# A change to a kernel

A Trainium2 kernel in Tile. Each change is traced through the code before it is run; then its result is given, and at the end why.

## The inputs

From the reference program:

~~~python
D_MODEL = 1024
BATCH = 1
SEQ = 1024
DEPTH = 2
N_MIXERS = 2
N_HEADS = 16
HEAD_DIM = D_MODEL // N_HEADS
CONV_WIDTH = 3
BRANCHES = ((128, 1), (512, 4), (2048, 16))
NUM_BUCKETS = 32
MAX_DISTANCE = 2048
D_FF = ((8 * D_MODEL // 3 + 255) // 256) * 256
EPS = 1e-6
NEG_INF = -1e30
kernel_name = "hybrid_shortconv_dilated_attn_swiglu"
_drawn_inputs = setup_inputs
def setup_inputs(seed: int = 0) -> dict:
    key = jax.random.key(seed)
    ks = jax.random.split(key, 14)
    n_conv = (DEPTH + 1) // 2
    n_attn = DEPTH // 2
    f32 = jnp.float32
    nrm = lambda k, shape, scale: jax.random.normal(k, shape, f32) * scale
    return {
        "x": nrm(ks[0], (BATCH, SEQ, D_MODEL), 1.0),
        "mix_norm": 1.0 + nrm(ks[1], (DEPTH, D_MODEL), 0.05),
        "ffn_norm": 1.0 + nrm(ks[2], (DEPTH, D_MODEL), 0.05),
        "final_norm": 1.0 + nrm(ks[3], (D_MODEL,), 0.05),
        "conv_w_in": nrm(ks[4], (n_conv, D_MODEL, 3 * D_MODEL), D_MODEL ** -0.5),
        "conv_kernel": nrm(ks[5], (n_conv, CONV_WIDTH, D_MODEL), CONV_WIDTH ** -0.5),
        "conv_w_out": nrm(ks[6], (n_conv, D_MODEL, D_MODEL), D_MODEL ** -0.5),
        "attn_w_qkv": nrm(ks[7], (n_attn, D_MODEL, 3 * D_MODEL), D_MODEL ** -0.5),
        "attn_w_out": nrm(ks[8], (n_attn, D_MODEL, D_MODEL), D_MODEL ** -0.5),
        "rel_bias": nrm(ks[9], (NUM_BUCKETS, N_HEADS), 0.2),
        "ffn_w_gate": nrm(ks[10], (DEPTH, D_MODEL, D_FF), D_MODEL ** -0.5),
        "ffn_w_up": nrm(ks[11], (DEPTH, D_MODEL, D_FF), D_MODEL ** -0.5),
        "ffn_w_down": nrm(ks[12], (DEPTH, D_FF, D_MODEL), D_FF ** -0.5),
    }
def setup_inputs(seed=0):
    import zlib
    import numpy as np
    out = dict(_drawn_inputs(seed))
    spreads = {}
    factors = {'rel_bias': 3.245}
    for name, (base, spread) in spreads.items():
        noise = np.random.default_rng([zlib.crc32(name.encode()), seed]).standard_normal(out[name].shape)
        drawn = base * np.exp(spread * noise) if base else spread * noise
        out[name] = __import__('jax').numpy.asarray(drawn.astype(out[name].dtype))
    for name, factor in factors.items():
        out[name] = (out[name] * factor).astype(out[name].dtype)
    return out
~~~

## The kernel

This version passes the check below. Parts that the changes do not touch are left out, as marked.

~~~python
import math
from itertools import chain
from contextlib import ExitStack
import numpy as np
import concourse.bass as bass
import concourse.tile as tile
from concourse import bass_isa, mybir
from concourse._compat import with_exitstack
F32 = mybir.dt.float32
F32R = mybir.dt.float32r
AF = mybir.ActivationFunctionType
ALU = mybir.AluOpType
PSUM = bass.MemoryType.PSUM
DRAM = bass.MemoryType.DRAM
S = 1024
D = 1024
DF = 2816
H = 16
KT = D // 128
FT = DF // 128
HALF = 512
NPAIR = H // 2
# ... lines 23 to 26 left out
WINOGRAD = (1, 2, 6, 5, 7, 3, 4)
DEEP, DEEPER = (2, 4), 10
WARM = 10
def paired(pairs, chunk, tiles):
    order = [f for c in range(0, pairs, chunk) for a in range(2) for f in range(2 * c + a, 2 * (c + chunk), 2)]
# ... lines 32 to 43 stand in the diff
N1, N2 = A1 * E1, A2 * E2
L1 = 15 * A1 + 16
L2 = 3 * A2 + 64
G0 = N1
G3 = G0 + N2
# ... lines 49 to 70 left out
def view(t, off, dims):
    return bass.AP(tensor=t.tensor, offset=t.offset + off, ap=[t.ap[0]] + [list(d) for d in dims])
@with_exitstack
def trunk(ctx: ExitStack, tc: tile.TileContext, x, gains_in, cwi, ck, cwo, wqkv, wo, relb,
# ... lines 75 to 79 left out
    dram = ctx.enter_context(tc.tile_pool(name="dram", bufs=1, space=DRAM))
    ctx.enter_context(tc.manual_schedule())
    def page(name, dt=F32):
        return pages.tile([128, 1024], dt, name=name, tag="page", bufs=PAGES)
    scope = {}
    def half_page(name, dt=F32):
        return scope["pool"].tile([128, 512], dt, name=name, tag="half", bufs=scope["halves"])
    def bank():
        return psum.tile([128, 512], F32, name="bank", tag="bank")
    def half(h):
        return slice(h * HALF, (h + 1) * HALF)
# ... lines 91 to 98 left out
    def split(src, dst=None, eng=nc.vector):
        w = src.shape[1]
        if dst is None:
            if w <= HALF:
                t = page("w", F32R)
                dst = t[:, :w], t[:, HALF:HALF + w]
            else:
                dst = page("w_hi", F32R)[:, :w], page("w_lo", F32R)[:, :w]
        hi, lo = dst
        nc.scalar.activation(hi, src, AF.Copy)
        eng.tensor_tensor(out=lo, in0=src, in1=hi, op=ALU.subtract)
        return hi, lo
    raw_src, raw_tile, raw_state = [], {}, [0]
    ops, made, op_state = [], {}, [0, 0]
# ... lines 113 to 119 left out
    def get_raw(i, ahead=2):
        load_raw(i + ahead)
        return raw_tile[i]
    def ensure(upto):
        while op_state[0] < min(upto + 1, len(ops)):
            key = ops[op_state[0] + 1][0] if op_state[0] + 1 < len(ops) else None
            if key in sums_of:
                sums_of.pop(key)()
            made[op_state[0]] = ops[op_state[0]][1]()
            op_state[0] += 1
    def take(key, ahead=1):
# ... lines 131 to 135 left out
    def add_slab(key, src):
        i = len(raw_src)
        raw_src.append(src)
        ops.append((key, lambda: split(get_raw(i)[:, :src.shape[1]])))
    def add_pair(u, rows, w, eng, upto, low=()):
# ... lines 141 to 158 left out
        def part(m):
# ... lines 160 to 167 left out
    def add_deep(unit, key, u, rows, upto):
# ... lines 169 to 183 left out
        def part(i):
# ... lines 185 to 189 left out
        def early(op):
# ... lines 191 to 201 left out
    def unit_order(nu, conv):
        order = [(0, 1), (1, 1), (0, 2), (1, 2), (2, 1), (2, 2), (3, 1)]
        if conv:
            order += [(3, 2), (4, 1), (4, 2)] + [(u, m) for m in (6, 7, 5, 4) for u in (0, 1)]
            order += [(2, 6), (0, 3), (2, 7), (1, 3), (2, 5), (3, 6), (2, 4), (3, 5), (3, 7), (2, 3), (3, 4), (3, 3)]
        else:
            order += [(3, 2)] + [(u, m) for m in (6, 7, 4, 5) for u in (0, 1)]
            order += [(2, 6), (0, 3), (1, 3), (2, 5), (2, 7)]
            order += [(3, 6), (2, 4), (2, 3), (3, 5), (3, 7), (4, 1), (3, 4), (3, 3)]
            for u in range(4, nu, 2):
                order += [(u, 6), (u, 5), (u, 7), (u + 1, 1), (u, 3), (u + 1, 6), (u + 1, 5), (u + 1, 7)]
                deep = [(u + 1, DEEPER + i) for i in DEEP_ORDER]
                order += deep[:4] + [(u + 1, 3), deep[4]] + [(u + 2, 1)] * (u + 2 < nu) + deep[5:]
            return order
        for u in range(4, nu - 1):
            order += [(u, 6), (u, 5), (u, 7), (u + 1, 1), (u + 1, 2), (u, 4), (u, 3)]
# ... lines 218 to 233 stand in the diff
                ahead.update({m: 6 if u < 5 else 2 * u + 6 for m in (1, 2)})
            elif u < 4:
                a = ((2, 5), (3, 7), (4, 7), (4, 9))[u]
                ahead = {m: a[m > 2] for m in WINOGRAD}
                if u == 2:
                    ahead[6] = 6
                if u < 2:
                    ahead = ({1: 2, 2: 3, 6: 4, 7: 5, 4: 5, 5: 5, 3: 5}, {1: 3, 2: 4, 6: 5, 7: 5, 4: 6, 5: 6, 3: 7})[u]
            elif u % 2:
                ahead = {m: 2 * u + 1 for m in WINOGRAD}
            else:
                ahead = {m: 2 * u + a for m, a in {1: 0 if u > 4 else 3, 6: 1, 5: 2, 7: 3, 3: 3}.items()}
            units.append(add_pair((key, u), [base + r for r in rows], HALF,
# ... lines 247 to 257 stand in the diff
            for n in range(0, KT, 4):
                r = len(raw_src)
                raw_src.extend(w[n + b][:, cols] for b in range(4))
                two = [add_pair((key, c, n + b), (r + b, r + b + 1), chunk * 128,
                                nc.vector,
                                lambda m, r=r: r + (3, 3, 6, 6, 4, 4, 5)[m - 1],
                                (1, 2, 6) if key == CONV and n == 0 else ()) for b in (0, 2)]
                ops.extend(t[m] for m in WINOGRAD for t in two)
        if key == CONV:
            for n in range(KT):
                add_slab(("co", 0, n), w[n][:, :CO * 128])
        for n in range(KT):
            add_slab(last + (n,), w[n][:, CO * 128 if key == CONV else pairs * 256:])
    def add_ffn(i):
        add_units(i, FT, lambda u, n: (wg, wu)[u % 2][i][u - u % 2 + n])
        add_down(i, wd[i], FFN_PAIRS, FFN_CHUNK, ("d", i))
# ... lines 274 to 285 stand in the diff
    add_ffn(1)
    def product(w, ks, acts, banks):
        whi, wlo = w
        n = len(ks)
        for i, k in enumerate(ks):
            ahi, alo = acts[k]
            a = slice(i * 128, (i + 1) * 128)
            first, last = i == 0, i == n - 1
            for (c0, c1), b in banks.items():
                s = slice(c0, c1)
                b = b[:, :c1 - c0]
                nc.tensor.matmul(b, whi[:, a], ahi[:, s], start=first, stop=False)
                nc.tensor.matmul(b, whi[:, a], alo[:, s], start=False, stop=False)
                nc.tensor.matmul(b, wlo[:, a], ahi[:, s], start=False, stop=last)
            yield
    def run(*gens):
        for _ in zip(*gens):
            pass
        for g in gens:
            for _ in g:
                pass
    HALVES = ((0, HALF), (HALF, S))
# ... lines 308 to 313 left out
    X = [None] * KT
    class Norm:
        def __init__(self, gi):
            self.g = gi
            self.h = {}
            self.acc = self.rstd = None
            self.put_off = None
        def flush(self):
            if self.put_off:
                self.put_off()
            self.put_off = None
        def gain(self, k):
            return gains[:, self.g, k:k + 1]
        def square(self, k, c0=0, c1=S, eng=nc.vector):
            s = slice(c0, c1)
            if self.acc is None:
                self.acc = page("acc")
                self.rstd = page("rstd")
            acc = self.acc
            if k == 0:
                nc.scalar.activation(acc[:, s], X[k][:, s], AF.Square)
                self.flush()
                return
            sq = page("sq")
            nc.scalar.activation(sq[:, s], X[k][:, s], AF.Square)
            self.flush()
            self.put_off = lambda: eng.tensor_tensor(out=acc[:, s], in0=acc[:, s], in1=sq[:, s], op=ALU.add)
        def add(self, k):
            hi, lo = page("h_hi", F32R), page("h_lo", F32R)
            nc.scalar.activation(hi, X[k], AF.Identity, scale=self.gain(k))
            nc.vector.scalar_tensor_tensor(lo, X[k], self.gain(k), hi, op0=ALU.mult, op1=ALU.subtract)
            self.h[k] = (hi, lo)
            self.square(k)
        def chained(self, k, c0, c1, late):
# ... lines 348 to 353 left out
            to = half_page("sq") if k > 1 else self.odd if k else acc
            nc.scalar.activation(to, X[k][:, s], AF.Square)
            add = lambda t: nc.vector.tensor_tensor(out=acc, in0=acc, in1=t, op=ALU.add)
# ... lines 357 to 368 left out
            elif k < KT - 1:
                add = lambda t: nc.vector.tensor_tensor(out=self.rest, in0=self.rest, in1=t, op=ALU.add)
# ... lines 371 to 373 left out
        def stats(self, c0, c1):
# ... lines 375 to 401 left out
    def bias_tables():
# ... lines 403 to 411 left out
        for oh, (c0, c1) in zip(ohs, cols):
            w, g = c1 - c0, int(c0 >= G0)
            b = bank()
            nc.tensor.matmul(b[:H, :w], rel, oh[:NBUCKET + 1, :w], start=True, stop=True)
            nc.vector.tensor_copy(t[g][:H, c0 - g * G0:c1 - g * G0], b[:H, :w])
        c0 = N2 - 1 - (3 * A2 + 31 + 63)
        b2, b3 = t[1][:H, c0:c0 + 64], t[1][:H, N2:N2 + 64]
        d, m = half_page("d"), half_page("m")
        d, m = d[:H, :64], m[:H, :64]
        nc.vector.tensor_tensor(out=m, in0=b2, in1=b3, op=ALU.max)
        nc.vector.tensor_tensor(out=d, in0=b2, in1=b3, op=ALU.min)
        nc.vector.tensor_tensor(out=d, in0=d, in1=m, op=ALU.subtract)
        nc.scalar.activation(d, d, AF.Exp)
        nc.scalar.activation(d, d, AF.Ln, bias=1.0)
        nc.vector.tensor_tensor(out=b2, in0=m, in1=d, op=ALU.add)
        nc.gpsimd.dma_start(tables[:, 0:G0], t[0][:H, :G0])
# ... lines 428 to 434 stand in the diff
                          for q in range(pairs) for m in range(1, 8)}
            self.plain = {f: dram.tile([128, S], F32, name=f"plain_{key}_{f}") for f in range(2 * pairs, tiles)}
            self.st, self.quads, self.hid, self.deep = {}, {}, {}, {}
            self.banks = set()
            self.ahead, self.now = 2, 0
            self.slow = ((0, chunk - 1),)
        def page(self, m, k):
            p = page("b", F32R)
            self.b[m][k] = p[:, :HALF], p[:, HALF:]
            return self.b[m][k]
        def hi(self, m, k, t, eng=nc.vector):
            hi, lo = self.page(m, k)
            nc.scalar.activation(hi, t, AF.Copy)
            return lambda: eng.tensor_tensor(out=lo, in0=t, in1=hi, op=ALU.subtract)
        def mm(self, u, m, b, start=False, ahead=None):
            hi, lo = take(("m", (self.key,) + u, m), ahead or self.ahead)
# ... lines 451 to 460 left out
        def add(self, t, b):
            nc.vector.tensor_tensor(out=t, in0=t, in1=b, op=ALU.add)
            return t
        def bank(self):
            b = bank()
            self.banks.add(b.tensor.name)
            return b
        def fresh(self, v, name):
            return half_page(name) if v.tensor.name in self.banks else v
        def first(self, u):
            d = self.st[u]
            if "q" in d:
                self.add(d["u1"], d.pop("q"))
            return d["u1"]
        def products(self, filled, hooks={}):
            for n, (u, m) in enumerate(self.order):
# ... lines 477 to 483 stand in the diff
                if (u, m) in hooks:
                    hooks[u, m]()
                filled(n)
        def whole(self, u, m, d):
            if m == 1:
                d["p"] = self.bank()
            elif m in (2, 5):
# ... lines 491 to 494 left out
            if (u, m) == (0, 6):
                self.first(0)
            if m == 4:
                self.out(u, (1, 0), d.pop("p"))
            elif m == 3:
# ... lines 500 to 506 stand in the diff
        def shallow(self, u, m, d):
            if m == 1:
                d["p"] = self.bank()
            elif m == 5:
# ... lines 511 to 515 left out
            elif m == 3:
                self.out(u, (0, 1), self.add(d.pop("u2"), d.pop("r")))
            if m in (5, 7) and "u3" in d and "r" in d:
                t = half_page("c22")
                nc.vector.tensor_tensor(out=t, in0=d["u3"], in1=d["r"], op=ALU.add)
# ... lines 521 to 542 left out
        def deepen(self, m):
# ... lines 544 to 551 left out
            def parts(t, place):
                if place == "b":
                    to = [quarter(k, 1) for k in range(2)]
                else:
                    if place == "page":
                        w = page("t", F32R)
                        hi, lo = w[:, :HALF], w[:, HALF:]
                    else:
                        hi, lo = half_page("t", F32R), half_page("t", F32R)
                    to = [[x[:, k * 256:k * 256 + 256] for x in (hi, lo)] for k in range(2)]
# ... lines 562 to 615 left out
        def feed(self, c):
            tiles = None
            for m in WINOGRAD + (None,):
# ... lines 619 to 633 left out
                tiles, last = new, m
# ... lines 635 to 642 left out
        def down(self, c, n, feed):
            p, r = {}, {}
            def add(n, h, b):
                if c == 0 and (n, h) not in done:
                    if X[n] is None:
                        X[n] = page("x")
                    nc.scalar.activation(X[n][:, half(h)], b, AF.Copy)
                    done.add((n, h))
                else:
                    nc.vector.tensor_tensor(out=X[n][:, half(h)], in0=X[n][:, half(h)], in1=b, op=ALU.add)
            done = set()
# ... lines 654 to 668 left out
        def idle(self, n):
            pass
        def rest(self, m):
            pass
        def at(self, u, m):
            return self.base + self.order.index((u, m))
        def run(self, start, hooks={}):
            self.base = op_state[1]
            last = self.nu - 1
            def filled(n):
# ... lines 679 to 696 left out
            prep = []
# ... lines 698 to 708 left out
    class Conv(Strassen):
        def __init__(self, norm):
            super().__init__(CONV, norm, 3 * KT // 2, CONV_PAIRS, CONV_CHUNK, KT, x)
            self.c, self.g, self.y, self.waiting = {}, {}, {}, []
            self.ready = False
            self.low = self.halved(range(CO))
        def operand(self, m, k, n, t):
            hi, lo = self.page(m, k)
            nc.scalar.activation(hi, t, AF.Identity, scale=self.norm.gain(n))
            nc.vector.scalar_tensor_tensor(lo, t, self.norm.gain(n), hi, op0=ALU.mult, op1=ALU.subtract)
        def squares(self, *ns):
            norm = self.norm
            if norm.acc is None:
                norm.acc, norm.rstd, self.upper = page("acc"), page("rstd"), page("acc2")
            for n in ns:
                acc = self.upper if n > 3 else norm.acc
                if n % 4 == 0:
                    nc.scalar.activation(acc, X[n], AF.Square)
                else:
                    sq = page("sq")
# ... lines 729 to 742 stand in the diff
            lo = None
            for k in range(4):
                stt(t3[k], X[4 + k][:, b], gain(4 + k), t3[k], op0=ALU.mult, op1=ALU.subtract)
                stt(t2[k], X[k][:, a], gain(k), t3[k], op0=ALU.mult, op1=ALU.add)
                nxt = self.hi(6, k, t2[k])
# ... lines 748 to 754 left out
            los = [self.hi(7, k, t3[k]) for k in range(4)]
# ... lines 756 to 782 left out
        def conv(self, t, j, h):
# ... lines 784 to 796 left out
        def work(self, u, c, v):
            q, part = divmod(u, 3)
# ... lines 799 to 817 left out
        def step(self, upto):
            while self.waiting and (upto is None or upto > 0):
                cost = next(self.waiting[0], None)
                if cost is None:
                    self.waiting.pop(0)
                elif upto is not None:
                    if cost == 0:
                        return
                    upto -= cost
        def idle(self, n):
            if self.ready:
                self.step(2)
# ... lines 830 to 861 left out
        def out(self, u, c, v):
            self.waiting.append(self.work(u, c, v))
        def mix(self, group1):
            norm = self.norm
            prep = self.operands()
            stats = norm.stats(0, S)
            def start(n):
# ... lines 869 to 906 left out
                elif n == 18:
                    nc.vector.tensor_tensor(out=norm.acc, in0=norm.acc, in1=self.upper, op=ALU.add)
                    del self.upper
                elif n == 20:
                    self.ahead = 3
            def gather():
                next(stats)
            def spread():
                run(stats)
                nc.scalar.activation(norm.acc, norm.rstd, AF.Square)
                self.ready = True
            self.base = op_state[1]
            ensure(self.at(0, 1))
            next(prep)
# ... lines 921 to 926 stand in the diff
            self.f, self.xg, self.xd, self.gate, self.storing, self.silus = {}, {}, {}, {}, [], {}
        def scaled(self, n, h, t, x=None):
            rstd = self.norm.rstd[:, half(h)]
            if x is None:
                nc.vector.scalar_tensor_tensor(t, X[n][:, half(h)], self.norm.gain(n), rstd, op0=ALU.mult, op1=ALU.mult)
            else:
                nc.vector.tensor_tensor(out=t, in0=x, in1=rstd, op=ALU.mult)
            return t
        def first_half(self):
            lo = None
            for k in range(KT):
                t = self.scaled(k, 0, half_page("hcol"))
                self.f[k] = t
                nxt = self.hi(1 + k // 4, k % 4, t)
# ... lines 941 to 953 left out
        def second_half(self):
            tt = lambda out, a, b, op: nc.vector.tensor_tensor(out=out, in0=a, in1=b, op=op)
            rstd = self.norm.rstd[:, half(1)]
# ... lines 957 to 1011 left out
        def idle(self, n):
            for key in [k for k, (m, f) in self.silus.items() if m < n]:
                self.silus.pop(key)[1]()
            last = n + 1 == len(self.order)
            for _ in range(100 if last else 1):
                while self.storing and (last or self.storing[0][0] < n) and next(self.storing[0][1], self) is self:
                    self.storing.pop(0)
        def feed_forward(self, stats, last_step, after, final=None):
            prep = []
# ... lines 1021 to 1050 left out
    def by_columns(key, ks, acts, pieces, each, between, wide=4, ahead=1, added=lambda i, n: None):
# ... lines 1052 to 1068 left out
    spill = [dram.tile([128, 1024], F32, name=f"spill{n}") for n in range(KT)]
    def into_ffn(i, norm):
# ... lines 1071 to 1073 left out
        def step(k):
            next(pre[0], None)
            sw.gained(k)
# ... lines 1077 to 1109 left out
        def last_step():
            run(pre[0])
            norm.flush()
        return sw, group1, norm.stats(HALF, S), last_step
    def load_bias(h):
        t = scope["pool"].tile([128, L1 + L2], F32, name="bias", tag="bias", bufs=2)
        base = tables.offset + h * G3
        nc.sync.dma_start(t[:, 0:L1], bass.AP(tensor=tables.tensor, offset=base, ap=[[1, 8], [A1, 16], [1, L1]]))
        nc.sync.dma_start(t[:, L1:L1 + L2], bass.AP(tensor=tables.tensor, offset=base + G0,
                                                    ap=[[1, 32], [A2, 4], [1, L2]]))
        return t
    odram = [dram.tile([128, 1024], F32, name=f"odram{n}") for n in range(NPAIR)]
    vdram = [dram.tile([S, 256], F32, name=f"vdram{g}") for g in range(NPAIR // 2)]
# ... lines 1123 to 1168 stand in the diff
            v = page("v")
            for b4 in range(4):
# ... lines 1171 to 1178 stand in the diff
                    if k % 2:
                        yield
                nc.scalar.activation(v[:, b4 * 256:b4 * 256 + 256], b, AF.Identity, scale=norm.r[:, t:t + 1])
                yield
            vd = vdram[g]
            for r in range(4):
                nc.sync.dma_start(bass.AP(vd.tensor, vd.offset + (512 * j + r) * 256,
                                          [[16 * 256, 32], [4 * 256, 4], [1, 256]]), v[32 * r:32 * r + 32])
        def load_values(p):
            src = vdram[p // 2]
            for a in range(2):
                off = src.offset + p % 2 * 128 + a * 64
                dims = slice(128 * a, 128 * a + 64)
                nc.scalar.dma_start(vx[:, 0:8, dims], bass.AP(src.tensor, off, [[256, 128], [128 * 256, 8], [1, 64]]))
# ... lines 1193 to 1225 stand in the diff
            st.update(lf=lf, lh=lh, ld=ld, lp=lp)
            klass = lambda u: kc[:, u * 128:u * 128 + 128]
            block = lambda u: ks[:, u * 128:u * 128 + 128]
            def mm(o, k, qoff, qdims):
                nc.tensor.matmul(o, k, view(qs, qoff, qdims), start=True, stop=False)
                nc.tensor.matmul(o, k, view(q2, qoff, qdims), start=False, stop=True)
            kd = [[128, 4], [1, 32]]
            for c in range(2):
# ... lines 1234 to 1237 left out
                for ih in range(2):
                    nc.vector.tensor_tensor(out=view(lf, ih * HALF + 64 * c, [[128, 4], [32, 2], [1, 32]]),
# ... lines 1240 to 1253 left out
            for j in range(0, 8, 2):
# ... lines 1255 to 1266 left out
                step = blk(j + 2) - blk(j + 1) if n == 2 else 8
# ... lines 1268 to 1289 left out
        def values(p, a, st):
# ... lines 1291 to 1313 left out
            n0 = slice(64 * a, 64 * a + 64)
# ... lines 1315 to 1320 left out
        def finish(p):
# ... lines 1322 to 1346 left out
            def parts(h):
# ... lines 1348 to 1368 left out
        def attended():
            while put_off:
                p, o, z = put_off.pop()
                nc.vector.tensor_tensor(out=o, in0=o, in1=z, op=ALU.mult)
                nc.gpsimd.dma_start(odram[p], o)
        put_off = []
        OZ, acts = {}, {}
        def slot(n, dense, ndense, late=0, hook=iter(())):
            def other(k):
                for _ in range(k):
                    next(dense, None)
            p, a = divmod(n, 2)
            if n < H:
                new = dict(bias=bias.pop(n))
                sc = scores(p, a, new)
            else:
# ... lines 1385 to 1390 stand in the diff
                    OZ[q] = page("o"), page("z")
                old = live.pop(n - 1)
                old.update(o=OZ[q][0], z=OZ[q][1])
# ... lines 1394 to 1400 stand in the diff
                used += 1
            for i in range(8):
                next(sc, None)
                next(pv, None)
                next(pv, None)
                if i >= late and i % 2 == 0:
                    other(1)
# ... lines 1408 to 1415 stand in the diff
                load_values(p)
            left = max(ndense - used, 0)
# ... lines 1418 to 1428 stand in the diff
                if i >= SOFT:
                    next(hook, None)
                other(left * (i + 1) // 8 - left * i // 8)
            run(extra)
        def load_attended(ps):
            raw = {p: page("oin") for p in ps}
            for p in ps:
                nc.sync.dma_start(raw[p], odram[p])
            return raw
        def split_attended(raw):
            return {p: split(t) for p, t in raw.items()}
        def out_product(g, ps, acts):
            for n in range(KT):
                w = take(("ao", g, n))
                for k in range(n, min(n + 3, KT)):
                    if X[k] is None:
                        X[k] = page("x")
                        nc.sync.dma_start(X[k], spill[k])
                for c in HALVES:
# ... lines 1448 to 1483 stand in the diff
        run(dense)
        return acts
    nc.scalar.dma_start(gains, gains_in)
    def load_first():
# ... lines 1488 to 1492 left out
        half_of = lambda t, src, h: nc.sync.dma_start(t[:, half(h)], src[:, half(h)])
# ... lines 1494 to 1516 left out
    for _ in range(WARM):
        nc.tensor.matmul(warm[:, :128], ones, ones, start=True, stop=True)
    last_part = []
    with tc.tile_pool(name="first", bufs=1) as scope["pool"]:
        scope["halves"] = 20
        conv = Conv(Norm(0))
# ... lines 1523 to 1537 stand in the diff
        group1("ao", range(AO, 8), acts)
        norm = Norm(4)
        def final(key, ks, hid):
            pieces = ((0, HALF), (HALF, 768), (768, S))
            sums, scale = [], []
            def each(n, c):
                s = slice(*c)
                if norm.acc is None:
                    norm.acc, norm.rstd = page("acc"), page("rstd")
# ... lines 1547 to 1581 left out
            def spread(diag):
                b = bank()
                w = diag.shape[1]
                nc.tensor.matmul(b[:, :w], ones, diag, start=True, stop=True)
                return b[:, :w]
# ... lines 1587 to 1602 left out
            last = len(pieces) - 1
# ... lines 1604 to 1606 left out
            rstd = spread(diag)
# ... lines 1608 to 1610 left out
def layouts(i):
# ... lines 1612 to 1614 left out
    def rows(w, pairs, chunk):
        k = w.shape[0] // 128
        return tiles(w).reshape(-1, 128, k, 128)[:, :, paired(pairs, chunk, k)].reshape(-1, 128, w.shape[0])
# ... lines 1618 to 1651 left out
~~~

## The check

Each version is built for the chip and then run in the instruction-level simulator with its race detector on. The run must end, and the outputs must be finite and agree with the reference within bounds. A version can fail by a data race, a semaphore race, a deadlock, NaN or inf, wrong values, a read of memory that it has not written, or a refusal by the build. The simulator fills memory that was never written with NaN and refuses most reads of bytes that still belong to an earlier tile. Tile gives a tile its slot at its first write; tiles of one tag take their slots in the order in which the code first writes them, while other ready work may be reordered; a deadlock over slots is found when the kernel is built.

## Change 1, to the kernel above

~~~diff
--- before.py
+++ after.py
@@ -32,12 +32,14 @@
     return order + list(range(2 * pairs, tiles))
 FFN_PAIRS, FFN_CHUNK = 9, 3
 CONV_PAIRS, CONV_CHUNK, CO = 0, 1, 4
-CONV = "conv"
+CONV, QK = "conv", "qk"
+QK_PAIRS = 6
 PAGES = 41
 SOFT = 4
 FIN0 = 2
 AO_WIDE = 5
 AO = 5
+FILL = (("v", 0), ("v", 1), ("v", 2), ("qk", 6), ("v", 3), ("qk", 7))
 DEEP_ORDER = (1, 2, 5, 6, 7, 3, 4)
 A1, E1 = 23, 31
 A2, E2 = 95, 7
@@ -218,16 +220,17 @@
         u = nu - 1
         return order[:-1] + [(u, 6), (u, 5), (u, 7), (u - 1, 3), (u, 4), (u, 3)]
     def add_units(key, nu, column):
+        early = key in (CONV, QK)
         units, slabs, base = [], {}, len(raw_src)
         raw_base[key] = base
         for u in range(nu):
-            if key == CONV:
+            if early:
                 rows = ((0, 1), (2, 6), (3, 7, 8), (4, 9, 10), (5, 11, 12))[u] if u < 5 else (2 * u + 3, 2 * u + 4)
             else:
                 rows = ((0, 1), (2, 5), (3, 6), (4, 7))[u] if u < 4 else (2 * u, 2 * u + 1)
             for n in range(len(rows)):
                 slabs[rows[n]] = column(u, n % 2)
-            if key == CONV:
+            if early:
                 a = {0: (6, 6, 6, 7, 7), 1: (6, 6, 7, 8, 8), 2: (8, 9, 9, 10, 10), 3: (10, 11, 12, 12, 13),
                      4: (12, 14, 13, 14, 15)}.get(u, (2 * u + 6,) * 5)
                 ahead = dict(zip((6, 7, 5, 4, 3), a))
@@ -247,11 +250,11 @@
                                   nc.vector,
                                   lambda m, a=ahead: base + a[m],
                                   {0: (5, 4), 1: (2, 5, 4), 2: (1, 2)}.get(u, ()) if key == CONV else ()))
-            if key != CONV and u > 4 and u % 2:
+            if not early and u > 4 and u % 2:
                 add_deep(units[u], key, u, [[base + r - 2 * (1 - v) for r in rows] for v in range(2)],
                          lambda i, u=u: base + 2 * u + {1: 1, 2: 1, 3: 3, 4: 3}.get(i, 2))
         raw_src.extend(slabs[r] for r in range(len(slabs)))
-        ops.extend(units[u][m] for u, m in unit_order(nu, key == CONV))
+        ops.extend(units[u][m] for u, m in unit_order(nu, early))
     def add_down(key, w, pairs, chunk, last):
         for c in range(0, pairs, chunk):
             cols = slice(c * 256, (c + chunk) * 256)
@@ -274,12 +277,14 @@
     add_units(CONV, 3 * KT // 2, lambda u, n: cwi[(1, 2, 0)[u % 3] * KT + u // 3 * 2 + n])
     add_down(CONV, cwo, CONV_PAIRS, CONV_CHUNK, ("co", 1))
     add_ffn(0)
-    for p in range(NPAIR):
-        for part in (1, 0):
-            add_slab(("qkv", p, part), wqkv[part * KT + p])
-        if p == 0 or p % 2 and p < NPAIR - 1:
+    add_units(QK, QK_PAIRS, lambda u, n: wqkv[(KT, 0)[n] + u])
+    for kind, g in FILL:
+        if kind == "v":
             for j in range(2):
-                add_slab(("v", (p + 1) // 2, j), wqkv[2 * KT + (p + 1) // 2 * 2 + j])
+                add_slab(("v", g, j), wqkv[2 * KT + 2 * g + j])
+        else:
+            for part in (1, 0):
+                add_slab(("qkv", g, part), wqkv[part * KT + g])
     for g in range(2):
         for n in range(KT):
             add_slab(("ao", g, n), wo[n][:, g * AO * 128:(AO * 128, D)[g]])
@@ -428,7 +433,9 @@
         nc.gpsimd.dma_start(tables[:, G0:G3], t[1][:H, :N2])
     class Strassen:
         def __init__(self, key, norm, nu, pairs, chunk, tiles, source):
-            self.key, self.norm, self.nu, self.order = key, norm, nu, unit_order(nu, key == CONV)
+            self.key, self.norm, self.nu = key, norm, nu
+            self.early = key in (CONV, QK)
+            self.order = unit_order(nu, self.early)
             self.pairs, self.chunk, self.tiles, self.source = pairs, chunk, tiles, source
             self.b = {m: [None] * 4 for m in range(1, 8)}
             self.parts = {(q, m): dram.tile([128, HALF], F32, name=f"part_{key}_{q}_{m}")
@@ -477,7 +484,7 @@
                 d = self.st.setdefault(u, {})
                 if m > DEEPER:
                     self.deeper(u, m - DEEPER)
-                elif self.key != CONV and u > 3:
+                elif not self.early and u > 3:
                     self.shallow(u, m, d)
                 else:
                     self.whole(u, m, d)
@@ -500,7 +507,7 @@
                 self.out(u, (0, 1), self.add(d.pop("u2"), d.pop("r")))
             elif m in (5, 7) and "u3" in d and "r" in d:
                 self.out(u, (1, 1), self.add(d.pop("u3"), d["r"]))
-            if m == 2 and u > 4 or (u, m) == (0, 4) or self.key == CONV and (u, m) == (3, 7):
+            if m == 2 and u > 4 or (u, m) == (0, 4) or self.early and (u, m) == (3, 7):
                 for x in {0: range(4), 3: (4,)}.get(u, (u,)):
                     self.out(x, (0, 0), self.first(x))
                     del self.st[x]["u1"]
@@ -729,14 +736,17 @@
                     nc.scalar.activation(sq, X[n], AF.Square)
                     nc.gpsimd.dma_start(out=acc, in_=sq, accum_op=ALU.add)
         def operands(self):
+            a = half(0)
+            for k in range(4):
+                self.operand(1, k, k, X[k][:, a])
+            yield
+            for k in range(4):
+                self.operand(2, k, 4 + k, X[4 + k][:, a])
+            yield
+            yield from self.differences()
+        def differences(self):
             gain, stt = self.norm.gain, nc.vector.scalar_tensor_tensor
             a, b = half(0), half(1)
-            for k in range(4):
-                self.operand(1, k, k, X[k][:, a])
-            yield
-            for k in range(4):
-                self.operand(2, k, 4 + k, X[4 + k][:, a])
-            yield
             t3, t2 = [half_page("t3") for k in range(4)], [half_page("t2") for k in range(4)]
             for k in range(4):
                 nc.scalar.activation(t3[k], X[k][:, b], AF.Identity, scale=gain(k))
@@ -921,6 +931,95 @@
             ensure(self.at(0, 2))
             self.run(start, {(0, 3): gather, (2, 5): spread})
             group1("co", self.plain, self.hid)
+    by_time = lambda t: view(t, 0, [[1, 16], [16, 32]])
+    by_residue = lambda t: view(t, 0, [[32, 16], [1, 32]])
+    class QueryKey(Conv):
+        def __init__(self, norm):
+            Strassen.__init__(self, QK, norm, QK_PAIRS, 0, 1, 0, None)
+            self.waiting, self.ready = [], False
+            self.kq = {(p, part): dram.tile([256, S], F32R, name=f"kq{p}_{part}")
+                       for p in range(NPAIR) for part in range(2)}
+        def tail(self, n):
+            self.operand(1 + n // 4, n % 4, n, X[n][:, half(0)])
+            self.norm.square(n)
+            nc.scalar.dma_start(spill[n], X[n])
+        def emit(self, p, part, h, v):
+            t, rstd = half_page("kq"), self.norm.rstd[:, half(h)]
+            if part == 1:
+                nc.vector.tensor_tensor(out=by_time(t), in0=by_residue(v), in1=by_residue(rstd), op=ALU.mult)
+            else:
+                nc.vector.scalar_tensor_tensor(t, v, 0.125, rstd, op0=ALU.mult, op1=ALU.mult)
+            yield 1
+            to = self.kq[p, part]
+            hi, lo = half_page("kq_hi", F32R), half_page("kq_lo", F32R)
+            split(t, (hi, lo))
+            nc.gpsimd.dma_start(to[:128, half(h)], hi)
+            nc.gpsimd.dma_start(to[128:, half(h)], lo)
+            yield 1
+        def work(self, u, c, v):
+            yield from self.emit(u, 1 - c[0], c[1], v)
+        def mix(self):
+            norm = self.norm
+            prep = self.differences()
+            stats = norm.stats(0, S)
+            x12 = []
+            def start(n):
+                if n == 0:
+                    next(prep)
+                    ensure(self.at(2, 2))
+                elif n == 1:
+                    next(prep)
+                elif n == 3:
+                    self.first(0)
+                    ensure(self.at(4, 1))
+                elif n == 4:
+                    self.first(1)
+                    ensure(self.at(4, 2))
+                elif n == 5:
+                    ensure(self.at(0, 6))
+                elif n == 6:
+                    ensure(self.at(1, 6))
+                elif n == 7:
+                    next(prep)
+                elif n == 8:
+                    self.first(2)
+                    ensure(self.at(0, 7))
+                elif n == 9:
+                    next(prep)
+                    next(prep)
+                elif n in (10, 12):
+                    next(prep)
+                elif n == 11:
+                    next(prep)
+                    self.first(3)
+                elif n == 13:
+                    self.first(4)
+                elif n == 14:
+                    next(prep, None)
+                elif n == 20:
+                    self.ahead = 3
+            def gather():
+                next(stats)
+            def spread():
+                run(stats)
+                self.ready = True
+            def load():
+                for k in range(4):
+                    x12.append(half_page("x12"))
+                    nc.sync.dma_start(x12[k], spill[k][:, half(1)])
+            def last_operand():
+                self.b[8] = [None] * 4
+                for k in range(4):
+                    self.operand(8, k, k, x12[k])
+            def filled(n):
+                start(n)
+                self.idle(n)
+            norm.flush()
+            self.base = op_state[1]
+            ensure(self.at(0, 2))
+            self.products(filled, {(1, 2): gather, (3, 1): spread, (5, 1): load, (5, 7): last_operand})
+            self.h = [[self.b[1 + 7 * h * (k < 4) + (1 + h) * (k > 3)][k % 4] for k in range(KT)] for h in range(2)]
+            self.step(None)
     class Swiglu(Strassen):
         def __init__(self, i, norm):
             super().__init__(i, norm, FT, FFN_PAIRS, FFN_CHUNK, FT, spill)
@@ -1123,46 +1222,27 @@
     zdram = [[dram.tile([2, S], F32, name=f"{x}dram{n}") for x in "zr"] for n in range(NPAIR)]
     def blk(j):
         return (j // 4) * HALF + (j % 4) * 8
-    def attention(norm):
+    def attention(norm, qk):
         KS, KC, QS, wv = {}, {}, {}, []
         qlo = [scope["pool"].tile([128, S], F32R, name=f"ql{a}") for a in range(2)]
         for a in range(2):
             nc.gpsimd.memset(qlo[a][64 - 64 * a:128 - 64 * a].bitcast(F32), 0.0)
         vx = scope["pool"].tile([128, 16, 192], F32, name="vx", tag="vx", bufs=1)
         nc.vector.memset(vx[:, :, 64:128], 1.0)
-        by_time = lambda t: view(t, 0, [[1, 16], [16, 32]])
-        by_residue = lambda t: view(t, 0, [[32, 16], [1, 32]])
-        parts = {}
-        def qkv(p, first=False):
-            parts[p] = {}
-            held = []
-            def evacuate(part, h, b):
-                rstd = norm.rstd[:, half(h)]
-                t = parts[p][part, h] = half_page("kq")
-                if part == 1:
-                    nc.vector.tensor_tensor(out=by_time(t), in0=by_residue(b), in1=by_residue(rstd), op=ALU.mult)
-                else:
-                    nc.vector.scalar_tensor_tensor(t, b, 0.125, rstd, op0=ALU.mult, op1=ALU.mult)
-            stats = None
+        def projections(p):
+            late = []
             for part in (1, 0):
                 w = take(("qkv", p, part), 2 - part)
                 for h in range(2):
                     b = bank()
-                    yield from product(w, range(KT), norm.h, {HALVES[h]: b})
-                    held.append((part, h, b))
-                    if first and (part, h) in ((0, 0), (0, 1)):
-                        stats = stats or norm.stats(0, S)
-                        next(stats, None)
-                    if not first or (part, h) == (0, 1):
-                        for e in held:
-                            evacuate(*e)
-                        held.clear()
+                    for _ in product(w, range(KT), qk.h[h], {HALVES[0]: b}):
+                        if late and next(late[0], None) is None:
+                            late.pop()
+                        yield
+                    late.append(qk.emit(p, part, h, b))
+                    next(late[0])
                     yield
-            if first:
-                yield from value_tiles(0, 0)
-            n = p - 1
-            if first or n < NPAIR - 2:
-                yield from value_tiles(0 if first else n // 2 + 1, 1 if first else n % 2)
+            run(*late)
         def value_tiles(g, j):
             if j == 0:
                 wv[:] = [take(("v", g, i), 1) for i in range(2)]
@@ -1171,8 +1251,8 @@
                 t = 4 * j + b4
                 b = bank()[:, :256]
                 for k in range(KT):
-                    (hi, lo), (whi, wlo) = norm.h[k], wv[k // 4]
-                    a, c = slice(t * 128, t * 128 + 128), slice(k % 4 * 256, k % 4 * 256 + 256)
+                    (hi, lo), (whi, wlo) = qk.h[j][k], wv[k // 4]
+                    a, c = slice(b4 * 128, b4 * 128 + 128), slice(k % 4 * 256, k % 4 * 256 + 256)
                     nc.tensor.matmul(b, hi[:, a], whi[:, c], start=k == 0, stop=False)
                     nc.tensor.matmul(b, hi[:, a], wlo[:, c], start=False, stop=False)
                     nc.tensor.matmul(b, lo[:, a], whi[:, c], start=False, stop=k == KT - 1)
@@ -1193,33 +1273,25 @@
                 for h in range(2):
                     nc.scalar.dma_start(vx[:, 8 + 4 * h:12 + 4 * h, dims],
                                         bass.AP(src.tensor, off + 512 * 256 * h, [[1024, 128], [256, 4], [1, 64]]))
-        def split_kq(p):
-            t = parts[p]
-            KS[p] = page("ka", F32R), page("kb", F32R)
-            KC[p] = page("kca", F32R), page("kcb", F32R)
-            QS[p] = page("qa", F32R), page("qb", F32R)
-            (ka, kb), (qa, qb) = KS[p], QS[p]
-            sub = lambda out, a, b: nc.vector.tensor_tensor(out=out, in0=a, in1=b, op=ALU.subtract)
-            copy = lambda out, a: nc.scalar.activation(out, a, AF.Copy)
+        def load_kq(n):
+            p, a = divmod(n, 2)
+            k, q = qk.kq[p, 1], qk.kq[p, 0]
+            rows = lambda t, r: bass.AP(t.tensor, t.offset + r * S, [[S, 64], [1, S]])
+            n0, n1 = (slice(64 * i, 64 * i + 64) for i in (a, 1 - a))
+            KS[n], QS[n] = page("ka", F32R), page("qa", F32R)
+            nc.sync.dma_start(KS[n][n0], rows(k, 64 * a))
+            nc.sync.dma_start(KS[n][n1], rows(k, 128 + 64 * a))
+            for m in (n0, n1):
+                nc.sync.dma_start(QS[n][m], rows(q, 64 * a))
+            nc.sync.dma_start(qlo[a][n0], rows(q, 128 + 64 * a))
+        def classes(n):
+            KC[n] = page("kca", F32R)
             for h in range(2):
-                s, k, q = half(h), t[1, h], t[0, h]
-                copy(ka[0:64, s], k[0:64])
-                copy(kb[64:128, s], k[64:128])
-                copy(qa[0:64, s], q[0:64])
-                copy(qb[64:128, s], q[64:128])
-                yield
-                sub(ka[64:128, s], k[0:64], ka[0:64, s])
-                sub(kb[0:64, s], k[64:128], kb[64:128, s])
-                copy(qa[64:128, s], q[0:64])
-                copy(qb[0:64, s], q[64:128])
-                yield
-                for kt, kc in zip(KS[p], KC[p]):
-                    copy(kc[:, s], view(kt, h * HALF, [[1, 4], [4, 128]]))
-                sub(qlo[0][0:64, s], q[0:64], qa[0:64, s])
-                sub(qlo[1][64:128, s], q[64:128], qb[64:128, s])
+                nc.scalar.activation(KC[n][:, half(h)], view(KS[n], h * HALF, [[1, 4], [4, 128]]), AF.Copy)
                 yield
         def scores(p, a, st):
-            ks, kc, qs = KS[p][a], KC[p][a], QS[p][a]
+            n = 2 * p + a
+            ks, kc, qs = KS[n], KC[n], QS[n]
             q2 = qlo[a]
             bias = st["bias"]
             lf, lh, ld, lp = page("lf"), half_page("lh"), page("ld"), page("lp")
@@ -1385,6 +1457,7 @@
                 sc = iter(())
             if n + 1 < H:
                 bias[n + 1] = load_bias(n + 1)
+                load_kq(n + 1)
             if n:
                 q, b = divmod(n - 1, 2)
                 if b == 0:
@@ -1394,7 +1467,7 @@
                 pv = values(q, b, old)
             else:
                 pv = iter(())
-            extra = iter(())
+            extra = later = iter(())
             used = 0
             if a == 0 and n and not late:
                 other(1)
@@ -1408,8 +1481,8 @@
                     used += 1
             run(sc)
             run(pv)
-            if a == 1 and p + 1 < NPAIR:
-                extra = split_kq(p + 1)
+            if n + 1 < H:
+                later = classes(n + 1)
             if a == 0 and p:
                 extra = finish(p - 1)
             if a == 0 and n < H:
@@ -1418,11 +1491,11 @@
             for i in range(8):
                 if a == 1 and i == 2:
                     attended()
-                if a == 1 or i < FIN0 or i > SOFT:
+                if i < FIN0 or i > SOFT:
                     next(extra, None)
+                if i > SOFT:
+                    next(later, None)
                 if i == SOFT:
-                    if a == 1:
-                        run(extra)
                     if n < H:
                         live[n] = new
                         run(softmax(new))
@@ -1448,36 +1521,34 @@
                     b = bank()
                     yield from product(w, ps, acts, {c: b})
                     add_to_x(n, {c: b})
-        for n in range(KT):
-            nc.scalar.dma_start(spill[n], X[n])
-            X[n] = None
+        X[:] = [None] * KT
         bias = {0: load_bias(0)}
-        later = iter(())
-        for i, _ in enumerate(qkv(0, first=True)):
-            if i == 4 * (KT + 1) - 1:
-                later = split_kq(0)
-            next(later, None)
-        run(later)
+        load_kq(0)
+        for j in range(2):
+            run(value_tiles(0, j))
+        run(classes(0))
         live = {}
         ahead_ao = [k for k, f in ops].index(("ao", 1, AO_WIDE - 1))
-        for p in range(NPAIR):
-            last = p == NPAIR - 1
-            if p < NPAIR - 2:
-                dense = qkv(p + 1)
-            elif not last:
-                done = load_attended(range(AO))
-                first = {}
-                def halves():
-                    for q, t in done.items():
-                        first[q] = split(t)
-                        yield
-                dense = chain(qkv(p + 1), out_product(0, range(AO), first))
-            hook = halves() if p == NPAIR - 2 else iter(())
-            slot(2 * p, dense, 24 if last else 29 if p == NPAIR - 2 else 27, 3 if last else 0, hook)
+        done, first = {}, {}
+        def fill():
+            for kind, g in FILL[1:]:
+                if kind == "qk":
+                    yield from projections(g)
+                else:
+                    for j in range(2):
+                        yield from value_tiles(g, j)
+            yield from out_product(0, range(AO), first)
+        def halves():
+            for q, t in done.items():
+                first[q] = split(t)
+                yield
+        dense = fill()
+        for n in range(H):
+            if n == H - 4:
+                done.update(load_attended(range(AO)))
+            hook = halves() if n == H - 4 else iter(())
+            slot(n, dense, 20 if n > H - 4 else 15, 3 if n == H - 2 else 0, hook)
             run(hook)
-            slot(2 * p + 1, dense, 22 if last else 27)
-            if p < NPAIR - 2:
-                run(dense)
         acts.update(split_attended(load_attended(range(AO, 7))))
         ensure(ahead_ao)
         slot(H, dense, 20)
@@ -1523,15 +1594,17 @@
         sw, group1, *rest = into_ffn(0, Norm(2))
         conv.mix(group1)
         norm = Norm(1)
+        qk = QueryKey(norm)
         tab = bias_tables()
         def after(n):
-            norm.add(n)
+            qk.tail(n)
             if n in (0, 2):
                 next(tab, None)
         sw.feed_forward(*rest, after)
+        qk.mix()
     with tc.tile_pool(name="second", bufs=1) as scope["pool"]:
         scope["halves"] = 8
-        acts = attention(norm)
+        acts = attention(norm, qk)
     with tc.tile_pool(name="third", bufs=1) as scope["pool"]:
         scope["halves"] = 20
         sw, group1, *rest = into_ffn(1, Norm(3))
~~~

### Trace

1. Inventory, in diff order.
- Constants: `QK`, `QK_PAIRS = 6`, `FILL`.
- `add_units`, `Strassen.__init__`, `products`, `whole`: the conv-style schedule (`early`) also serves QK.
- Weight queue: 6 QK units, then the `FILL` slabs, replace the per-pair qkv/v slabs.
- `Conv.operands` is split into `operands` and `differences`.
- New `QueryKey`: DRAM tiles `kq{p}_{part}` [256, 1024] F32R, halves `kq`, `kq_hi`, `kq_lo`, `x12`, a new `b[8]`, and `h`.
- Attention: `projections`, `value_tiles` on `qk.h`, `load_kq` by DMA into `ka`, `qa` and `qlo`, and `classes`. `split_kq` goes.
- `slot` and the driver use one `dense` generator with quotas 15 and 20.
- The main part calls `qk.tail` and `qk.mix`.

2. Weight order for six units. For u = 0..4 the rows are (0,1), (2,6), (3,7,8), (4,9,10), (5,11,12). For u = 5, `(2 * u + 3, 2 * u + 4)` gives (13,14). The keys are 0..14 with no gap, as `slabs[r] for r in range(len(slabs))` needs. A middle unit, u = 2, has `column(2,0)`, `column(2,1)`, `column(2,0)`, the same three-row form as conv.

3. Does the order cover each product once? The base list has (3,2), (4,1), (4,2), then m = 6,7,5,4 for u = 0,1, then the rest. The loop for u = 4 adds (4,6), (4,5), (4,7), (5,1), (5,2), (4,4), (4,3). The return drops the last and appends (5,6), (5,5), (5,7), (4,3), (5,4), (5,3). `ops` and `self.order` both use `early`, so takes and queue agree.

4. Which weight is row 0? `wqkv[(KT,0)[n] + u]` puts the key at n = 0. `self.emit(u, 1 - c[0], c[1], v)` gives part 1 for row 0, and part 1 was `wqkv[KT + p]` before. The rows match.

5. Is `rstd` ready when outputs are emitted? The first output is at (0,4), index 16. `spread` hooks (3,1), index 6, and sets `ready` after `run(stats)`. Squares are flushed by `norm.flush()` before. This closes.

6. The operand map `self.b[1 + 7 * h * (k < 4) + (1 + h) * (k > 3)]`: h=0 gives b[1] and b[2]; h=1 gives b[8] and b[3]. b[8] is built from `x12`, loaded from `spill[k][:, half(1)]`, which `tail` wrote earlier in program order, a tracked DRAM tile. b[3] should be the gained second half of X[4..7]; the writing lines are left out, as are the `differences` yields after `nxt = self.hi(6, k, t2[k])`.

7. Are late pairs projected before they are loaded? `value_tiles` yields 5 times a tile, 20 a call, 40 a group. `projections` yields 4 × 9 = 36. Finish counts: v1 40, v2 80, qk6 116, v3 156, qk7 192, with `run(*late)` on step 193. `load_kq(12)` is traced at the start of slot 11, after 11 × 15 = 165. `load_kq(14)` is at the start of slot 13, after 13 × 15 = 195. Both writes precede their reads, the latter by two steps. Steps 193 to 195 enter `out_product` with k = 0..2; `halves` has run in slot 12 from i = 4, and `done` was loaded at `n == H - 4`. v1 is complete after slot 2, v3 before slot 12.

8. `late` in `projections`: after eight product steps the earlier generator gives its second yield, then None, and is popped. Then `late.append(...)` and `next(late[0])` reach the new one. No bank is left unevacuated.

9. Data layout of `load_kq`. For a = 0, `KS[n][n0]` takes hi rows 0..63 and `KS[n][n1]` takes lo rows 128..191. For a = 1, partitions 64..127 take hi rows 64..127, and partitions 0..63 take rows 192..255. This reproduces ka = (k hi, k lo) and kb = (k lo, k hi). `QS` holds hi in both halves, and `qlo[a][n0]` gets the lo rows while its other half stays zero. Values agree with `split_kq`.

10. Legality of the new transfers, by dtype and issuing engine. `emit` writes `to[:128, half(h)]` from `kq_hi` through `nc.gpsimd.dma_start`. Source and destination are both F32R. The Trainium skill's DMA page says a float32r source is read as float32, so a float32r destination always counts as a cast, and casts are for SWDGE only. These GpSimd stores are therefore allowed.

11. Now the loads. `KS[n], QS[n] = page("ka", F32R), page("qa", F32R)` are float32r destinations. `rows` builds `bass.AP(t.tensor, ...)` on the `kq` tensors, created with `dram.tile([256, S], F32R, ...)`. The issuer is `nc.sync.dma_start(KS[n][n0], rows(k, 64 * a))`. Could equal dtypes exempt it? By the same rule the source counts as float32 and the destination stays float32r, so it is a cast on the SP queue, which is HWDGE. The page states that this restriction is enforced at build time. No `.bitcast(F32)` stands on either side; only the `qlo` memset has one.

12. The same holds for the two `QS[n][m]` loads and for `qlo[a][n0]`, since `qlo` is F32R too. The first trip is `load_kq(0)` before slot 0, outside any condition, so the fault is met while the kernel is traced. In the printed passing code other HWDGE loads, `raw[p]` from `odram`, `X[k]` from `spill`, `load_bias` and `vx`, land in F32 tiles, with F32R made later by `split` for `raw[p]`. They do not exempt the new form.

13. Slots for pages: b[1], b[2], b[3], b[8] keep 16 pages alive into attention. KS, QS, KC take one each per head instead of two each per pair. The full sum of 41 pages rests partly on omitted lines and cannot be formed.

14. Weighing. Ordering, quotas, rows and statistics hold on the printed lines. The thinnest is the 193 against 195 count. The float32r loads on the sync queue are certain on every schedule and come before any simulation. The expected result is a build refusal at `load_kq(0)`; the remaining doubt is whether the builder lets equal float32r dtypes through.

Verdict before the run: the build refuses it (chance of passing: 23 in 100).

### Result

The version was refused by the build.

~~~text
ValueError: only gpsimd can initiate dmas that cast (dtypes that differ, or float32r to float32r), but attempted to cast in_=AP(tensor=Tile(name='kq0_1_2937', shape=VecI64([256, 1024]), dtype=dt.float32r, base_partition=0, manual_sbuf_range=None, manual_base_name=None, donated_from=None), offset=0, ap=[[1024, 64], [1, 1024]], const_val=None, runtime_checks=(), dep_tracking_offset=None) to out=AP(tensor=Tile(name='ka_10050', shape=VecI64([128, 1024]), dtype=dt.float32r, base_partition=0, manual_sbuf_range=None, manual_base_name=None, donated_from=None), offset=0, ap=[[1024, 64], [1, 1024]], const_val=None, runtime_checks=(), dep_tracking_offset=None)
  line 1719, in kernel: trunk(tc, aps["x"], aps["gains"], aps["conv_w_in"], aps["conv_kernel"],
  line 1607, in trunk: acts = attention(norm, qk)
  line 1526, in attention: load_kq(0)
  line 1282, in load_kq: nc.sync.dma_start(KS[n][n0], rows(k, 64 * a))
~~~

## Trying a fix

Steps 11 and 12 found it: `load_kq(0)` issues `KS[n][n0]` from `kq0_1` to `ka` on `nc.sync`, float32r to float32r. The `n1`, `QS[n][m]` and `qlo[a][n0]` loads repeat the slip. All four need a queue that may cast, as the stores in `emit` already have.

~~~diff
--- before.py
+++ after.py
@@ -1280,9 +1280,9 @@
             n0, n1 = (slice(64 * i, 64 * i + 64) for i in (a, 1 - a))
             KS[n], QS[n] = page("ka", F32R), page("qa", F32R)
-            nc.sync.dma_start(KS[n][n0], rows(k, 64 * a))
-            nc.sync.dma_start(KS[n][n1], rows(k, 128 + 64 * a))
+            nc.gpsimd.dma_start(KS[n][n0], rows(k, 64 * a))
+            nc.gpsimd.dma_start(KS[n][n1], rows(k, 128 + 64 * a))
             for m in (n0, n1):
-                nc.sync.dma_start(QS[n][m], rows(q, 64 * a))
-            nc.sync.dma_start(qlo[a][n0], rows(q, 128 + 64 * a))
+                nc.gpsimd.dma_start(QS[n][m], rows(q, 64 * a))
+            nc.gpsimd.dma_start(qlo[a][n0], rows(q, 128 + 64 * a))
         def classes(n):
             KC[n] = page("kca", F32R)
~~~

All four float32r loads now leave from GpSimd, the queue the message permits, and the float32r operands keep their dtype for the matmuls. The values were already rounded by `split`, so a second rounding should leave them alone. The loads now share an issuing queue with the `kq` and `odram` stores, so a wait for a page could hold those back. The page total of 41 and the 193 against 195 count remain untested and are the larger doubts. Chance of passing: 70 in 100.

The patched version passed the check.

The run confirms that GpSimd may issue the float32r loads, that the page total and quotas hold in the check, and that the outputs agree; the patched version was not run on a chip. The patch cures the fault for the check. It gives up the sync queue for these loads, which now share GpSimd's with the `kq` and `odram` stores. Viewing both sides with `.bitcast(F32)` could keep `nc.sync`.

## Why change 1 failed

The rule is the message's own: only gpsimd may start a DMA that casts, and float32r to float32r counts as a cast. It is tied to the issuing queue, so the GpSimd stores in `emit`, traced earlier during `qk.mix()`, passed. Before the change `split_kq` built these tiles on chip with activations and subtractions, and the sync and scalar loads named in step 12 landed in F32 tiles.

On a chip. The build refuses this version, so no program exists and nothing reaches a chip.

The trace in hindsight. The trace's verdict was right. Step 11, with the rule quoted in step 10, decided it, and step 12 named the first call.

Step 8 is false where it says "after eight product steps the earlier generator gives its second yield". That yield comes on the first product step of the next bank, and the generator is popped on the second.

Step 5 says the first output is at "(0,4), index 16". This rests on left-out lines, since the printed `m in (5, 7)` branch may emit earlier, at (0,5), index 14. Either way it follows `spread` at index 6.

Step 6 left the `differences` yields open, and step 13 left the page total open. The patched version keeps both pieces of code and passed the check.

The result settles the doubt in step 14: equal float32r dtypes are not let through on the sync queue.

To carry over. When a change moves F32R tiles by DMA, check each DMA's dtypes against its issuing queue. A float32r destination is a cast even from a float32r source, so the sync and scalar queues cannot issue it; the repair issued these loads from GpSimd.
